# A change to a kernel

A Trainium2 kernel in raw Bass. Each change is traced through the code before it is run; then its result is given, and at the end why.

## The inputs

From the reference program:

~~~python
D_MODEL = 1024
BATCH = 1
SEQ = 256
DEPTH = 4
N_MIXERS = 3
HEAD_DIM = 64
N_HEADS = 12
MIX_WIDTH = N_HEADS * HEAD_DIM
N_MEM = 256
N_MEM_HEADS = 4
MEM_WIDTH = N_MEM_HEADS * HEAD_DIM
ROPE_DIM = HEAD_DIM // 4
ROPE_THETA = 500000.0
POS_OFFSET_RANGE = 8192
IDX_HEADS = 8
IDX_DIM = 64
TOPK_MAX = 256
QBLOCK_A = 64
DIL_PAIRS = ((128, 1), (512, 4), (2048, 16))
B_GROUP_HEADS = 4
B_V_DIM = MIX_WIDTH // B_GROUP_HEADS
MOBA_BLOCK = 256
MOBA_TOPK = 3
QBLOCK_C = 16
D_FF = -(-8 * D_MODEL // (3 * 256)) * 256
ALPHA = (2 * DEPTH) ** 0.25
BETA = (8 * DEPTH) ** -0.25
LN_EPS = 1e-5
WIDTH_A = 3 * MIX_WIDTH + IDX_HEADS * IDX_DIM + IDX_HEADS + IDX_DIM + MEM_WIDTH
WIDTH_BC = 3 * MIX_WIDTH + MEM_WIDTH
DEPTH_2 = 2
RW_HEADS = 8
RW_HEAD = 64
RW_DIM = RW_HEADS * RW_HEAD
RW_LORA_W = 64
RW_LORA_A = 64
RW_LORA_G = 128
RW_SPLITS = [RW_DIM, 2 * RW_DIM, 3 * RW_DIM, 3 * RW_DIM + RW_LORA_W,
             3 * RW_DIM + RW_LORA_W + RW_LORA_A]
SG_GROUPS = 4
SG_CHUNK = 128
def setup_inputs(seed=0):
    out = dict(first_inputs(seed))
    for name, value in second_inputs(seed + 1).items():
        if name != "x":
            out[name + "_2"] = value
    return out
def setup_inputs(seed=0):
    import zlib
    import numpy as np
    out = dict(_drawn_inputs(seed))
    spreads = {}
    factors = {'mem_ln_g': 8.0,
     'mem_ln_b': 5.239,
     'idx_kn_g': 6.04,
     'idx_kn_b': 8.0,
     'rw_w2_2': 8.0,
     'rw_a0_2': 2.786,
     'rw_k_k_2': 6.945,
     'rw_k_a_2': 4.851,
     'rw_gn_g_2': 8.0,
     'rw_gn_b_2': 8.0,
     'sg_ln_g_2': 8.0,
     'sg_ln_b_2': 8.0,
     'mla_q_norm_2': 8.0,
     'mla_kv_norm_2': 8.0,
     'moe_b_group_2': 8.0,
     'moe_b_expert_2': 8.0}
    for name, (base, spread) in spreads.items():
        noise = np.random.default_rng([zlib.crc32(name.encode()), seed]).standard_normal(out[name].shape)
        drawn = base * np.exp(spread * noise) if base else spread * noise
        out[name] = jnp.asarray(drawn.astype(out[name].dtype))
    for name, factor in factors.items():
        out[name] = (out[name] * factor).astype(out[name].dtype)
    return out
~~~

## The kernel

This version passes the check below. Parts that the changes do not touch are left out, as marked.

~~~python
import math
from contextlib import ExitStack, contextmanager
import numpy as np
import concourse.bass as bass
from concourse import mybir
ALU = mybir.AluOpType
ACT = mybir.ActivationFunctionType
AX = mybir.AxisListType
F32 = mybir.dt.float32
I32 = mybir.dt.int32
U32 = mybir.dt.uint32
P = 128
D = 1024
SEQ = 256
NT = SEQ // P
KD = D // P
MASKED = -1.0e30
TAKEN = -2.0e30
LN_EPS = 1e-5
DEPTH = 4
HEADS, DH = 12, 64
MIX = HEADS * DH
MEM_HEADS = 4
# ... lines 24 to 64 left out
SECOND_LAYERS = DEPTH_2
# ... lines 66 to 69 left out
FIRST_CHUNKS = (((2304, 512), (2816, 328), (0, 512), (512, 512), (1024, 512), (1536, 512), (2048, 256)), BC_CHUNKS, BC_CHUNKS)
# ... lines 71 to 124 left out
    def skip(self, k=1):
        self.n += k
    def next(self, k=1):
        self.n += k
        return self.value()
# ... lines 130 to 139 left out
def rounds(eng, count, per):
    first = {t: t.n for t in per}
# ... lines 142 to 151 left out
def build(nc, A, out):
    ctx = ExitStack()
    with ctx:
# ... lines 155 to 158 left out
        ring = ctx.enter_context(nc.sbuf_tensor("ring", [P, RING, SLOT], F32))
# ... lines 160 to 162 left out
        small = ctx.enter_context(nc.sbuf_tensor("small", [P, 128], F32))
# ... lines 164 to 177 left out
        xT = at(0, KD, SEQ)
        mixT = at(2048, KD, SEQ)
        memT = at(4096, KD, SEQ)
# ... lines 181 to 188 left out
        ATT = QKT + 21 * SEQ + NT * 512
# ... lines 190 to 201 left out
        ki2 = at(ATT, NT, 2, DH)
# ... lines 203 to 220 left out
        PAIR = GATE + 768
# ... lines 222 to 225 left out
        spreadT = at(PAIR + 2560, NT, P)
        pair_y = at(PAIR + 2816, D)
        gathering = at(PAIR + 3840, NT, P)
        gated = at(PAIR + 4096, NT, P)
        moe_sum = at(2048, NT, D)
# ... lines 231 to 278 left out
        bn = small[:, 32:56].rearrange("p (t f) -> p t f", t=NT)
        mean_var = small[:, 56:60].rearrange("p (t f) -> p t f", t=NT)
# ... lines 281 to 291 left out
        lin = psum("lin", 4)
        trp = psum("trp", 2)
        sco = psum("sco", 2)
# ... lines 295 to 297 left out
        proj_done = sem("proj_done")
# ... lines 299 to 307 left out
        pair_turned, pair_PT_done = sem("pair_turned"), sem("pair_PT_done")
# ... lines 309 to 311 left out
        unit_PT_done, unit_summed, unit_stored = sem("unit_PT_done"), sem("unit_summed"), sem("unit_stored")
# ... lines 313 to 317 left out
        pair_out, combined, y_added = sem("pair_out"), sem("combined"), sem("y_added")
# ... lines 319 to 335 left out
        dve_step = sem("dve_step")
        root_asked, root_done = sem("root_asked"), sem("root_done")
# ... lines 338 to 366 left out
        def _(sp):
# ... lines 368 to 380 left out
            def load_chunk(w, c, n, per=4):
                K = w.shape[0]
# ... lines 383 to 570 left out
        def _(pe):
# ... lines 572 to 583 left out
            t_y = Tally(y_added)
            t_taken = Tally(y_taken)
            t_selected, t_out = Tally(selected), Tally(pair_out)
# ... lines 587 to 590 left out
            pairs_done = [0]
# ... lines 592 to 599 left out
            def mm(o, lhsT, rhs, start=True, stop=True):
                return nc.tensor.matmul(o, lhsT, rhs, start=start, stop=stop)
# ... lines 602 to 665 left out
            def linear_chunk(srcT, K, n, after_each=None, fresh=False):
                kt = K // P
                per = min(4, kt)
                pair = 2 * (lin_items[0] % 2)
                lin_items[0] += 1
                if t_proj.due():
                    pe.wait_ge(proj_done, t_proj.value())
                for k0 in range(0, kt, per):
                    s = slot()
                    w = ring[:, s, 0:per * n].rearrange("p (k n) -> p k n", k=per)
                    for t in range(NT):
                        if fresh and (k0 == 0 or t == NT - 1):
                            await_transposes(0 if k0 else (3, 1)[t])
                        for k in range(per):
                            last = mm(lin[:, pair + t, 0:n], srcT[:, k0 + k, t * P:(t + 1) * P], w[:, k, :],
                                      start=k0 + k == 0, stop=k0 + k == kt - 1)
                        if t == NT - 1:
                            last.then_inc(slots_used, 1)
                        if after_each is not None:
                            after_each()
# ... lines 686 to 688 left out
            def next_memory_kv(between):
# ... lines 690 to 692 left out
                if t_proj.due():
                    pe.wait_ge(proj_done, t_proj.value())
# ... lines 695 to 703 left out
            def transposes(pieces, free_slots=0):
                b = tr_items[0] % 2
                tr_items[0] += 1
                if t_tr.due():
                    pe.wait_ge(tr_done, t_tr.value())
                for j, src in enumerate(pieces):
                    ins = nc.tensor.transpose(trp[0:src.free_size(), b, j * P:(j + 1) * P], src, ident[:, :])
                    if j == len(pieces) - 1:
                        ins.then_inc(tr_full, 1)
                    elif free_slots:
                        ins.then_inc(slots_used, 1)
                        free_slots -= 1
                assert not free_slots
# ... lines 717 to 745 left out
            def cross_values(h, layer):
                pe.wait_ge(pt_done, t_pt.next())
                for b in range(2):
                    if t_pv.due():
                        pe.wait_ge(pv_done, t_pv.value())
                    for k in range(NT):
                        if layer and h >= 2:
                            v = xa_late_v[:, k, 256 * (h - 2) + P * b:256 * (h - 2) + P * b + P]
                        else:
# ... lines 755 to 761 stand in the diff
                    j = base + i
                    parts, _, causal_pair = pairs[i]
# ... lines 764 to 774 left out
                def turn(i):
                    j = base + i
                    causal_pair = pairs[i][2]
                    for e in range(2):
                        pe.wait_ge(pair_exps, 2 * j + e + 1)
                        if i > 0:
                            pe.wait_ge(pair_PT_done, 2 * (j - 1) + e + 1)
# ... lines 782 to 786 left out
                def values(i):
                    j = base + i
                    _, v, causal_pair = pairs[i]
# ... lines 790 to 797 stand in the diff
                            c = turned_columns(k, causal_pair)
                            lo = at_column + SEQ - (c.stop - c.start)
                            for e in range(2):
                                last = mm(bank[64 * e:64 * e + 64, lo:at_column + SEQ], weights[e][k] if weights else ones[:, :],
                                          pair_PT[j % 2][:, e, c], start=k == 0, stop=k == NT - 1)
                    last.then_inc(pair_summed, 1)
# ... lines 804 to 817 stand in the diff
                def qk(qb, kb):
                    return [[(qkT[64 * e:64 * e + 64, qb, :], qkT[64 * e:64 * e + 64, kb, :])] for e in range(2)]
                def columns_of(source, lo):
                    return [[source[:, k, lo + 64 * e:lo + 64 * e + 64] for k in range(NT)] for e in range(2)]
                pairs = [(qk(b, 6 + b), columns_of(proj, 1536 + P * b), True) for b in range(HEADS // 2)]
                mem_pairs = [(qk(17 + b, 19 + b), columns_of(mkv, 256 + P * b), False) for b in range(MEM_HEADS // 2)]
                return pairs, mem_pairs
            def unit_scores():
                await_transposes()
                for n, (u, g) in enumerate(UNIT_ITEMS):
# ... lines 828 to 835 left out
                    yield
# ... lines 837 to 842 stand in the diff
                        last = nc.tensor.transpose(trp[:, e, to:to + P], unit_P[u][:, e, lo:lo + P], ident[:, :])
                    last.then_inc(unit_turned, 1)
            def unit_values(u, banks, proj):
                pe.wait_ge(unit_PT_done, 2 * u + 2)
                flat = banks.rearrange("p a b -> p (a b)")
                for j in range(4):
                    for k in range(NT):
                        c = turned_columns(k, True)
                        for e in range(2):
                            v = 1536 + 192 * (2 * u + e) + 64 * j
                            last = mm(flat[64 * e:64 * e + 64, SEQ * (j + 1) - (c.stop - c.start):SEQ * (j + 1)],
                                      proj[:, k, v:v + 64] if j < 3 else ones[:, :], unit_PT[:, e, c], start=k == 0, stop=k == NT - 1)
                last.then_inc(unit_summed, 1)
            def ffn(second_tile=None):
# ... lines 857 to 898 left out
                for u in range(FFN_UNITS):
# ... lines 900 to 903 left out
                    if u == 0:
                        pe.wait_ge(proj_done, t_proj.n + 2)
# ... lines 906 to 932 left out
            def linear_columns(srcT, chunks, between=None, inside=None, fresh=False):
                for c in range(chunks):
                    pair = 2 * (lin_items[0] % 2)
                    lin_items[0] += 1
                    if t_proj.due():
                        pe.wait_ge(proj_done, t_proj.value())
# ... lines 939 to 1115 left out
            def mla():
# ... lines 1117 to 1167 left out
                pairs = []
# ... lines 1169 to 1172 left out
                first = attend_pairs(pairs)
                output_linear(mixT, stored={b: (pair_stored, first + 1 + b) for b in range(KD)})
            def memory_attention(layer):
# ... lines 1176 to 1184 left out
                def first_scores():
                    pe.wait_ge(proj_done, t_proj.n + 1)
# ... lines 1187 to 1189 left out
                first = t_pv.n + 4
                for h in range(0, XA_HEADS, 2):
                    for n in range(2):
                        cross_turn(h + n)
                    if h == 0:
                        pe.wait_ge(proj_done, t_proj.n + 2)
# ... lines 1196 to 1200 left out
            def next_values():
# ... lines 1202 to 1204 left out
                if t_proj.due():
                    pe.wait_ge(proj_done, t_proj.value())
# ... lines 1207 to 1219 left out
            def moe(layer):
# ... lines 1221 to 1254 left out
                def expert_parts(k):
                    parts = []
                    for _ in range(TOGETHER):
# ... lines 1258 to 1261 left out
                def gather():
                    pe.wait_ge(selected, t_selected.next())
                    for half in range(2):
                        for k in range(4):
                            for t in range(NT):
                                last = mm(trp[:, banks[half], k * P:(k + 1) * P], moe_x[:, t, half, k, :], gathering[:, t, :],
                                          start=t == 0, stop=t == NT - 1)
# ... lines 1269 to 1274 stand in the diff
                        else:
                            for s in last_slots:
                                pe.wait_ge(slot_full[s], full[s].next(16))
                        for f in range(2):
                            for r, s in zip(expert_rows, last_slots):
                                wd = slot_rows(s).rearrange("p (k n) -> p k n", k=2)
                                ins = mm(lin[r, n, :], pair_hT[:, 2 + f, r], wd[:, f, n * 512:(n + 1) * 512], start=False, stop=f == 1)
                                if n + f == 2:
# ... lines 1283 to 1288 stand in the diff
                    last.then_inc(combined, 1)
                pe.wait_ge(x_ordered, layer + 1)
                gather()
                t_y.skip(NT)
                for i in range(ROUNDS):
# ... lines 1294 to 1303 left out
                    if i:
                        pe.wait_ge(pair_out, t_out.next())
# ... lines 1306 to 1319 left out
                    if i:
                        pe.wait_ge(y_added, t_y.next())
                        t_y.skip(1)
                    elif values_ahead(layer):
                        pe.wait_ge(proj_done, t_proj.n + 2)
# ... lines 1325 to 1343 left out
                    if i == 0:
                        pe.wait_ge(overflow_known, layer + 1)
# ... lines 1346 to 1355 stand in the diff
                            for slots, lo in (((0, 1), 0), ((2, 3), SEQ)):
                                for k in range(KD):
                                    wk = ring[:, slots[k // 4], :].rearrange("p (k n) -> p k n", k=4)
                                    last = mm(sco[:, 0, lo:lo + SEQ], wk[:, k % 4, f * P:(f + 1) * P], xT[:, k, :],
# ... lines 1360 to 1363 left out
                        for f in range(4):
                            wd = ring[:, 4 + f // 2, :].rearrange("p (k n) -> p k n", k=2)
                            for t in range(NT):
                                for n in range(2):
                                    last = mm(lin[:, 2 * t + n, :], rest_hT[:, f, t * P:(t + 1) * P], wd[:, f % 2, n * 512:(n + 1) * 512],
# ... lines 1369 to 1379 stand in the diff
                if t:
# ... lines 1381 to 1383 left out
            for layer in range(FIRST_LAYERS):
                kind = kind_of(layer)
                proj = projA if kind == 0 else projBC
                width = WIDTH_A if kind == 0 else WIDTH_BC
                widths = [n for _, n in FIRST_CHUNKS[kind]]
                if layer == 0:
                    memory_left = memory_columns()
                    for c, n in enumerate(widths[:3]):
                        linear_chunk(xT, D, n, (lambda: next(memory_left)) if c == 2 else None, c == 0)
# ... lines 1393 to 1395 left out
                    linear(memT, D, 512, True)
                else:
                    await_transposes()
                    linear_by_tile(xT, D, widths[:2], lambda: x_columns(1, 1))
                    linear_chunk(xT, D, widths[2])
                qm = width - MEM_HEADS * DH
                def memory_heads():
                    transposes([proj[:, t, qm + b * P:qm + (b + 1) * P] for b in range(2) for t in range(NT)])
                    transposes([mkv[:, t, b * P:(b + 1) * P] for b in range(2) for t in range(NT)])
                def sequence_head(b0):
                    transposes([proj[:, t, (b0 + b) * P:(b0 + b + 1) * P] for b in range(2) for t in range(NT)])
                def sequence_heads():
                    pe.wait_ge(rope_done, t_rope.next())
# ... lines 1409 to 1436 stand in the diff
                            for step in range(2):
# ... lines 1438 to 1445 left out
                            yield
                if kind == 0:
                    hold(2)
                    pe.wait_ge(rope_done, t_rope.next())
# ... lines 1450 to 1465 stand in the diff
                elif kind == 1:
                    linear_chunk(xT, D, widths[3])
                    for _ in sequence_heads():
                        pass
                    pe.wait_ge(proj_done, t_proj.n + 2)
                    memory_heads()
                    score_units()
                else:
# ... lines 1474 to 1480 stand in the diff
                pairs, mem_pairs = first_block_pairs(kind, proj)
                t_taken.skip(NT)
                if kind == 1:
                    hold(1)
# ... lines 1485 to 1492 stand in the diff
                else:
                    first = attend_pairs(mem_pairs + pairs, last_chunk)
                    output_linear(mixT, 0, order=(0, 1, 2, 3, 6, 7, 4, 5),
                                  stored={b: (pair_stored, first + 1 + (b + 2 if b < 6 else b - 6)) for b in range(KD)})
# ... lines 1497 to 1503 left out
            for layer in range(SECOND_LAYERS):
# ... lines 1505 to 1520 left out
                if layer + 1 < SECOND_LAYERS:
                    even_lin()
                    pe.wait_ge(y_added, t_y.n - 1)
# ... lines 1524 to 1530 left out
        def _(act):
# ... lines 1532 to 1540 left out
            pairs_done = [0]
# ... lines 1542 to 1545 left out
            def evacuate_chunks(K, chunks, dst):
                for lo, n in chunks:
                    act.wait_ge(slots_used, used.next(max(1, K // 512)))
                    pair = 2 * (lin_items[0] % 2)
                    lin_items[0] += 1
                    proj_items[0] += 1
                    nc.scalar.activation(dst[:, :, lo:lo + n], lin[:, pair:pair + 2, 0:n],
                                         ACT.Copy).then_inc(proj_done, 1)
# ... lines 1554 to 1567 left out
            def attend_pairs(kinds, between=None):
                base, count = pairs_done[0], len(kinds)
                pairs_done[0] += count
                def exps(i, e):
                    j, causal_pair = base + i, kinds[i]
                    act.wait_ge(pair_maxima, 2 * j + e + 1)
                    if not causal_pair and j >= 3:
                        act.wait_ge(pair_turned, 2 * (j - 3) + 2)
                    for t in range(NT):
                        c = logit_columns(t, causal_pair)
                        p = pair_P[j % 3][:, e, c]
                        last = nc.scalar.activation(p, p if causal_pair else logit_bank(j, e)[:, c], ACT.Exp, bias=pair_max[:, j % 3, e, t:t + 1],
                                                    scale=-1.0 if causal_pair else 1.0)
                    last.then_inc(pair_exps, 1)
                def turned(i, e):
                    j = base + i
                    act.wait_ge(pair_turned, 2 * j + e + 1)
                    if j >= 2:
                        act.wait_ge(pair_summed, j - 1)
                    n = turned_columns(NT - 1, kinds[i]).stop
                    nc.scalar.activation(pair_PT[j % 2][:, e, 0:n], trp[:, e, 0:n], ACT.Copy).then_inc(pair_PT_done, 1)
                for e in range(2):
                    exps(0, e)
                if between is not None:
                    between()
                for i in range(count):
                    for e in range(2):
                        if i + 1 < count:
                            exps(i + 1, e)
                        turned(i, e)
# ... lines 1598 to 1772 left out
            def moe(layer):
# ... lines 1774 to 1791 left out
                if values_ahead(layer):
                    even_lin()
                    act.wait_ge(slots_used, used.next(2))
                    act.wait_ge(y_added, NT)
                    lin_items[0] += 1
                    proj_items[0] += 1
                    nc.scalar.activation(kept_v, lin[:, 0:2, :], ACT.Copy).then_inc(proj_done, 1)
                for i in range(ROUNDS):
# ... lines 1800 to 1805 left out
                    nc.scalar.activation(spreadT.rearrange("p a b -> p (a b)"), trp[:, banks[1], 0:NT * P], ACT.Copy).then_inc(tr_done, 1)
                    if i + 1 < ROUNDS:
                        gathered()
                    if i == ROUNDS - 1:
                        act.wait_ge(lin_full, t_lin.next())
                        nc.scalar.activation(pair_y[:, 0:512], lin[:, 0, :], ACT.Copy).then_inc(pair_out, 1)
                        act.wait_ge(slots_used, used.next(2 * TOGETHER))
                        nc.scalar.activation(pair_y[:, 512:D], lin[:, 1, :], ACT.Copy).then_inc(pair_out, 1)
                        break
                    act.wait_ge(slots_used, used.next(2 * TOGETHER))
                    nc.scalar.activation(pair_y, lin[:, 0:2, :].rearrange("p a b -> p (a b)"), ACT.Copy).then_inc(pair_out, 1)
# ... lines 1817 to 1819 left out
                if values_ahead(layer):
                    act.wait_ge(proj_done, proj_items[0])
# ... lines 1822 to 1830 left out
            for layer in range(FIRST_LAYERS):
                kind = kind_of(layer)
                proj = projA if kind == 0 else projBC
                chunks = FIRST_CHUNKS[kind]
# ... lines 1835 to 1847 left out
                def sequence_heads(blocks=range(0, 12, 2)):
                    for b in blocks:
                        evacuate_transposes(qkT[:, b:b + 2, :], scale=DH ** -0.5 if b < 6 else 1.0)
                def last_chunk():
                    evacuate_chunks(D, chunks[-1:], proj)
                mem_pairs = [False] * (MEM_HEADS // 2)
                if kind == 0:
                    used.skip(1)
                    for b in (12, 14):
# ... lines 1857 to 1871 stand in the diff
                    evacuate_chunks(D, chunks[3:4], proj)
                    sequence_heads()
                    memory_heads()
                    unit_exponents(0)
                    evacuate_chunks(D, chunks[4:5], proj)
# ... lines 1877 to 1879 left out
                    attend_pairs(mem_pairs)
                    unit_turns(1)
# ... lines 1882 to 1890 stand in the diff
                columns(xT)
# ... lines 1892 to 1896 left out
                columns(xT)
            for layer in range(SECOND_LAYERS):
# ... lines 1899 to 1903 left out
                tile_columns(xT, 0)
# ... lines 1905 to 1919 left out
        def _(pool):
# ... lines 1921 to 1924 left out
            with rounds(pool, ROOTS // 2, {asked: 2}):
                for b in range(2):
                    pool.wait_ge(root_asked, asked.next())
                    nc.gpsimd.tensor_tensor(root_out[:, b, :], root_in[:, b, :], root_power, ALU.pow).then_inc(root_done, 1)
        @block.vector
        def _(dve):
# ... lines 1931 to 1938 left out
            t_root = Tally(root_done)
            t_gm, t_gm_done = Tally(gm_full), Tally(gm_done)
            t_y = Tally(y_added)
            t_taken = Tally(y_taken)
            t_combined, t_selection = Tally(combined), Tally(selection_used)
            root_items = [0]
            pairs_done = [0]
# ... lines 1946 to 1958 left out
            def ask_root(v, op, c, scale=None):
                b, n = root_items[0] % 2, v.shape[1]
                root_items[0] += 1
                if scale is None:
                    V.tensor_scalar(root_in[:, b, 0:n], v, c, None, op).then_inc(root_asked, 1)
                else:
                    V.tensor_scalar(root_in[:, b, 0:n], v, scale, c, ALU.mult, op).then_inc(root_asked, 1)
                return root_out[:, b, 0:n]
            def rsqrt(v, op, c):
                answer = ask_root(v, op, c)
                dve.wait_ge(root_done, t_root.next())
# ... lines 1970 to 1977 left out
            def scaled(rows, t, s, dst=None):
                dst = rows if dst is None else dst
                V.bn_aggr(mean_var[:, t, :], bn[:, t, :]).then_inc(dve_step, 1)
                dve.wait_ge(dve_step, t_step.next())
                rstd = ask_root(mean_var[:, t, 1:2], ALU.add, LN_EPS)
                V.scalar_tensor_tensor(dst[:, t, :], rows[:, t, :], mean_var[:, t, 0:1], ring[:, s, 0:D], ALU.subtract, ALU.mult).then_inc(dve_step, 1)
                dve.wait_ge(dve_step, t_step.next())
                dve.wait_ge(root_done, t_root.next())
# ... lines 1986 to 2045 left out
            def add_groups(u):
                dve.wait_ge(unit_exps, u + 1)
                first, second, third = [[unit_P[u][:, :, unit_columns(t, g)] for t in range(NT)] for g in range(3)]
# ... lines 2049 to 2055 left out
            def store_unit(u, banks):
# ... lines 2057 to 2060 left out
                V.tensor_tensor(mixT[:, 3 * u:3 * u + 3, :], flat[:, 0:3 * SEQ].rearrange("p (j q) -> p j q", j=3),
                                unit_rinv.unsqueeze(1).to_broadcast([P, 3, SEQ]), ALU.mult).then_inc(unit_stored, 1)
                dve.wait_ge(unit_stored, u + 1)
            def attend_pairs(masks, blocks, between=None):
                base, count = pairs_done[0], len(masks)
                pairs_done[0] += count
                def maxima(i):
                    j, mask = base + i, masks[i]
                    dve.wait_ge(pair_logits, j + 1)
                    if j >= 3:
                        dve.wait_ge(pair_turned, 2 * (j - 3) + 2)
                    for e in range(2):
                        if mask is None:
                            ins = V.tensor_reduce(pair_max[:, j % 3, e, :], logit_bank(j, e).rearrange("p (t k) -> p t k", t=NT), AX.X, ALU.max,
                                                  negate=True)
                        else:
                            for t in range(NT):
                                c = logit_columns(t, True)
                                ins = V.tensor_tensor_reduce(pair_P[j % 3][:, e, c], logit_bank(j, e)[:, c], mask[:, t, 0:P * (t + 1)], -1.0, -3 * MASKED,
                                                             ALU.add, ALU.min, pair_max[:, j % 3, e, t:t + 1])
                        ins.then_inc(pair_maxima, 1)
                def store(i):
                    j = base + i
                    bank = lin[:, 2 + j % 2, :]
                    dve.wait_ge(pair_summed, j + 1)
                    V.reciprocal(pair_rinv, bank[:, SEQ:2 * SEQ]).then_inc(dve_step, 1)
                    dve.wait_ge(dve_step, t_step.next())
# ... lines 2088 to 2096 stand in the diff
                    if i > 0:
                        store(i - 1)
                store(count - 1)
            def cross_attention():
                def maxima(h):
                    dve.wait_ge(logit_full, t_logit.next())
                    V.tensor_reduce(negmax[:, h % 2, :], sco[:, h % 2, :].rearrange("p (t k) -> p t k", t=NT), AX.X, ALU.max, negate=True).then_inc(smax_done, 1)
# ... lines 2104 to 2133 left out
            def select_keys():
                for t in range(NT):
# ... lines 2136 to 2140 left out
                    V.tensor_scalar(dsa_mask[:, t, :], idx_score[:, t, :], TAKEN, 1.0, ALU.is_equal, ALU.subtract).then_inc(dve_step, 1)
# ... lines 2142 to 2151 left out
            def centre_and_scale(v, sq, n, eps):
# ... lines 2153 to 2158 left out
                V.tensor_tensor(v, v, spread(s, n), ALU.subtract).then_inc(dve_step, 1)
# ... lines 2160 to 2168 left out
            def mixer_ab():
# ... lines 2170 to 2314 left out
                for t in range(NT):
# ... lines 2316 to 2365 left out
                    pairs = lambda a: a.rearrange("p (h o d) -> p h o d", o=2, d=64)
# ... lines 2367 to 2412 left out
            def route(layer):
# ... lines 2414 to 2425 left out
                for t in range(NT):
# ... lines 2427 to 2438 left out
                    V.tensor_tensor(router[:, t, 10:11], top8[:, t, 1:2], top8[:, t, 0:1], ALU.subtract).then_inc(vec_for_act, 1)
# ... lines 2440 to 2446 left out
                e2, total, norm, first, second = [router[:, :, c:c + 1] for c in (11, 9, 12, 13, 14)]
# ... lines 2448 to 2464 left out
            def gate_columns():
                first, second = [router[:, :, c:c + 1] for c in (13, 14)]
# ... lines 2467 to 2477 left out
            def moe(layer):
# ... lines 2479 to 2486 left out
                def add_combined():
                    for t in (1, 0):
                        dve.wait_ge(combined, t_combined.next())
                        dve.wait_ge(y_added, t_y.next())
                        V.tensor_tensor(moe_sum[:, t, :], moe_sum[:, t, :], lin[:, 2 * (1 - t):2 * (1 - t) + 2, :].rearrange("p a b -> p (a b)"),
                                        ALU.add).then_inc(y_added, 1)
# ... lines 2493 to 2496 left out
                for t in (1, 0):
                    V.tensor_scalar(moe_sum[:, t, :], x[:, t, :], ALPHA_2, None, ALU.mult).then_inc(y_added, 1)
# ... lines 2499 to 2513 left out
                for s in expert_slots(place[0], held_slots(layer)):
# ... lines 2515 to 2520 stand in the diff
                    for t in range(NT):
                        ins = V.scalar_tensor_tensor(late_gates[:, t, :], place_of[:, t, 0:EXPERTS], float(PLACES), gates[:, t, 0:EXPERTS], ALU.is_ge, ALU.mult)
                    ins.then_inc(rest_added[layer], 1)
                    with rounds(dve, EXPERTS, {t_rest_silu: 4, t_output: 1, t_added: 1}) as i:
# ... lines 2525 to 2529 left out
                        for t in range(NT):
                            ins = V.scalar_tensor_tensor(moe_sum[:, t, :], lin[:, 2 * t:2 * t + 2, :].rearrange("p a b -> p (a b)"),
                                                         late_gates[:, t, bass.ds(i, 1)], moe_sum[:, t, :], ALU.mult, ALU.add)
                        ins.then_inc(rest_added[layer], 1)
                    dve.wait_ge(rest_added[layer], t_added.next())
                if layer + 1 < SECOND_LAYERS:
                    passed(2)
# ... lines 2537 to 2566 stand in the diff
            V.memset(ones[:, :], 1.0).then_inc(dve_step, 1)
            dve.wait_ge(dve_step, t_step.next())
# ... lines 2569 to 2591 left out
            V.tensor_scalar(rope_tmp[:, 0, 0:32], rope_tmp[:, 0, 0:32], ROUND, None, ALU.subtract).then_inc(dve_step, 1)
# ... lines 2593 to 2600 left out
            for layer in range(FIRST_LAYERS):
                kind = kind_of(layer)
                proj = projA if kind == 0 else projBC
# ... lines 2604 to 2614 left out
                if kind == 0:
                    dve.wait_ge(proj_done, t_proj.next(kv_ahead + 2))
# ... lines 2617 to 2619 left out
                    for t in range(NT):
                        ki = proj[:, t, 2824:2888]
                        V.tensor_scalar(proj[:, t, 2816:2824], proj[:, t, 2816:2824], (IDX_HEADS * DH) ** -0.5, None, ALU.mult)
                        V.bn_stats(bn[:, t, 0:6], ki).then_inc(dve_step, 1)
                        dve.wait_ge(dve_step, t_step.next())
                        V.bn_aggr(mean_var[:, t, :], bn[:, t, 0:6]).then_inc(dve_step, 1)
                        dve.wait_ge(dve_step, t_step.next())
                        rstd = rsqrt(mean_var[:, t, 1:2], ALU.add, LN_EPS)
                        V.scalar_tensor_tensor(ki, ki, mean_var[:, t, 0:1], ring[:, s, 0:DH], ALU.subtract, ALU.mult).then_inc(dve_step, 1)
                        dve.wait_ge(dve_step, t_step.next())
                        V.scalar_tensor_tensor(ki, ki, rstd, ring[:, s, DH:2 * DH], ALU.mult, ALU.add).then_inc(dve_step, 1)
# ... lines 2631 to 2640 left out
                    dve.wait_ge(proj_done, t_proj.next(3 + 1 - kv_ahead))
# ... lines 2642 to 2644 left out
                else:
                    dve.wait_ge(proj_done, t_proj.next(kv_ahead + 3))
# ... lines 2647 to 2704 left out
~~~

## The check

Each version is built for the chip and then run in the instruction-level simulator with its race detector on. The run must end, and the outputs must be finite and agree with the reference within bounds. A version can fail by a data race, a semaphore race, a deadlock, NaN or inf, wrong values, a read of memory that it has not written, or a refusal by the build. The simulator fills memory that was never written with NaN and refuses most reads of bytes that still belong to an earlier tile. The race detector takes semaphore waits and drains, with what follows from them, as order. Queue order serves between TensorE's matmuls and transposes, except in the row-tile case below; on another engine it does not order a compute instruction's write after an earlier compute instruction's read, whatever the distance. It also counts as data races, when nothing orders them, two engines on one PSUM bank and 32-partition quadrant, reads included; two matmuls from different row tiles of one tiling mode into one bank and quadrant; and two Pool instructions in which different Q7 cores both read or both write the same 16 partitions, the cores being counted from each operand's start partition. A wait on an engine's compute instruction covers its earlier compute instructions. Most reads of SBUF or PSUM bytes last written under another tensor's name are refused, padding included.

## Change 1, to the kernel above

~~~diff
--- before.py
+++ after.py
@@ -755,7 +755,7 @@
                             v = xa_v[:, k, 256 * h + P * b:256 * h + P * b + P]
                         last = mm(cross_bank(h, b), v, PT[:, h % 2, k, :], start=k == 0, stop=k == NT - 1)
                     last.then_inc(pv_full, 1)
-            def attend_pairs(pairs, between=None, banks_free=None):
+            def attend_pairs(pairs, between=None, behind_logits=None, banks_free=None, behind_turns=None):
                 base, count = pairs_done[0], len(pairs)
                 pairs_done[0] += count
                 def logits(i):
@@ -790,8 +790,10 @@
                     pe.wait_ge(pair_PT_done, 2 * j + 2)
                     if j >= 2:
                         pe.wait_ge(pair_stored, j - 1)
-                    if i == 0 and banks_free is not None:
-                        banks_free()
+                    if i == 0:
+                        pe.wait_ge(proj_done, t_proj.n + 2)
+                        if banks_free is not None:
+                            banks_free()
                     bank = lin[:, 2 + j % 2, :]
                     for at_column, weights in ((0, v), (SEQ, None)):
                         for k in range(NT):
@@ -804,14 +806,18 @@
                 logits(0)
                 if between is not None:
                     between()
-                pe.wait_ge(proj_done, t_proj.n + 2)
+                pe.wait_ge(proj_done, t_proj.n + (1 if between is not None else 2))
                 logits(1)
+                if behind_logits is not None:
+                    behind_logits()
                 for i in range(count):
                     turn(i)
                     if i + 2 < count:
                         logits(i + 2)
                     if i > 0:
                         values(i - 1)
+                if behind_turns is not None:
+                    behind_turns()
                 values(count - 1)
                 return base
             def first_block_pairs(kind, proj):
@@ -837,6 +843,8 @@
             def turn_unit(u):
                 pe.wait_ge(unit_added, u + 1)
                 for e in range(2):
+                    if u:
+                        pe.wait_ge(pair_PT_done, 2 * pairs_done[0] + e - 1)
                     for t, k in key_blocks(True):
                         lo = unit_columns(t, 0).start + k * P
                         to = turned_columns(k, True).stop - SEQ + t * P
@@ -1269,6 +1277,7 @@
                         last.then_inc(tr_full, 1)
                 def last_outputs():
                     last_slots = [next(next_slot) for _ in range(TOGETHER)]
+                    unread(4)
                     for n in range(2):
                         if n == 0:
                             pe.wait_ge(first_half_loaded, 16 * TOGETHER * (layer + 1))
@@ -1283,6 +1292,16 @@
                                     ins.then_inc(slots_used, 1)
                         if n == 0:
                             ins.then_inc(lin_full, 1)
+                            unread(1)
+                            pe.wait_ge(pair_out, t_out.next())
+                            combine_half(0)
+                        unread(1)
+                def unread(n):
+                    for _ in range(n):
+                        mm(sco[:, 0, :], memT[:, 0, 0:P], memT[:, 0:2, :].rearrange("p a b -> p (a b)"))
+                def combine_half(n):
+                    for t in (1, 0):
+                        mm(lin[:, 2 * (1 - t) + n, :], spreadT[:, t, :], pair_y[:, n * 512:(n + 1) * 512]).then_inc(combined, 1)
                 def combine(t):
                     for n in range(2):
                         last = mm(lin[:, 2 * (1 - t) + n, :], spreadT[:, t, :], pair_y[:, n * 512:(n + 1) * 512])
@@ -1346,10 +1365,10 @@
                         overflow = pe.value_load(ints[0:1, 16 + layer:17 + layer], min_val=0, max_val=1)
                 tr_items[0] += 4 * ROUNDS
                 t_tr.skip(4 * ROUNDS)
-                pe.wait_ge(pair_out, t_out.next(2))
+                pe.wait_ge(pair_out, t_out.next())
                 t_loaded, t_hidden, t_added = Tally(rest_loaded[layer]), Tally(rest_hidden[layer]), Tally(rest_added[layer])
                 with pe.If(overflow):
-                    pe.wait_ge(y_added, t_y.n)
+                    pe.wait_ge(y_added, t_y.n + 2)
                     with rounds(pe, EXPERTS, {t_loaded: 96, t_hidden: 4, t_added: 1}):
                         pe.wait_ge(rest_loaded[layer], t_loaded.next(96))
                         for f in range(4):
@@ -1369,11 +1388,7 @@
                                               start=f == 0, stop=f == 3)
                         last.then_inc(rest_output[layer], 1)
                     pe.wait_ge(rest_added[layer], t_added.next())
-                for n in range(2):
-                    if n == 0:
-                        pe.wait_ge(y_added, t_y.n)
-                    for t in (1, 0):
-                        mm(lin[:, 2 * (1 - t) + n, :], spreadT[:, t, :], pair_y[:, n * 512:(n + 1) * 512]).then_inc(combined, 1)
+                combine_half(1)
                 t_y.skip(2 * NT)
             pe.wait_ge(x_loaded, 16 * 2)
             for t in range(NT):
@@ -1409,28 +1424,36 @@
                     for b0 in range(0, 12, 2):
                         sequence_head(b0)
                         yield
+                def heads_behind_first():
+                    yield
+                    for _ in range(3):
+                        next(heads_left)
+                        yield
                 def memory_heads_inside():
+                    next(scores_left)
                     yield
                     pe.wait_ge(proj_done, memory_ready)
                     memory_heads()
                     yield
                 def heads_inside():
                     pe.wait_ge(rope_done, t_rope.next())
-                    sequence_head(0)
-                    sequence_head(2)
-                    yield
+                    for b0 in (0, 4):
+                        sequence_head(b0)
+                        sequence_head(b0 + 2)
+                        yield
                     pe.wait_ge(proj_done, memory_ready)
                     memory_heads()
                     yield
-                    for b0 in (4, 8):
-                        sequence_head(b0)
-                        sequence_head(b0 + 2)
-                        yield
+                    sequence_head(8)
+                    sequence_head(10)
+                    yield
                 def score_units():
                     scores_left = unit_scores()
                     linear_chunk(xT, D, widths[4], lambda: next(scores_left))
                     linear_chunk(xT, D, widths[5], lambda: next(scores_left, None))
                 def index_scores():
+                    transposes([ki2[:, t, :, :].rearrange("p a d -> p (a d)") for t in range(NT)])
+                    yield
                     await_transposes()
                     for t in range(NT):
                         for h in range(0, IDX_HEADS, 4):
@@ -1450,16 +1473,14 @@
                     for b0 in range(0, 4, 2):
                         transposes([proj[:, t, 2304 + (b0 + b) * P:2304 + (b0 + b + 1) * P] for b in range(2) for t in range(NT)],
                                    1 if b0 == 0 else 0)
-                    transposes([ki2[:, t, :, :].rearrange("p a d -> p (a d)") for t in range(NT)])
                     memory_ready = t_proj.n + 2
                     scores_left = index_scores()
-                    linear_chunk(xT, D, widths[3], lambda: next(scores_left, None))
+                    linear_chunk(xT, D, widths[3], lambda: next(scores_left))
                     memory_left = memory_heads_inside()
                     linear_chunk(xT, D, widths[4], lambda: next(memory_left, None))
-                    linear_chunk(xT, D, widths[5])
                     heads_left = sequence_heads()
-                    for _ in range(3):
-                        next(heads_left)
+                    first_heads = heads_behind_first()
+                    linear_chunk(xT, D, widths[5], lambda: next(first_heads))
                     linear_chunk(xT, D, widths[6], lambda: next(heads_left, None))
                     pe.wait_ge(dots_done, t_dots.n + 2)
                     last_chunk = None
@@ -1474,7 +1495,8 @@
                     linear_chunk(xT, D, widths[3])
                     memory_ready = t_proj.n + 2
                     heads_left = heads_inside()
-                    linear_chunk(xT, D, widths[4], lambda: next(heads_left))
+                    next(heads_left)
+                    linear_chunk(xT, D, widths[4], lambda: next(heads_left, None))
                     def last_chunk():
                         linear_chunk(xT, D, widths[5])
                 await_transposes()
@@ -1485,8 +1507,8 @@
                     turn_unit(0)
                     pe.wait_ge(proj_done, t_proj.n + 2)
                     pe.wait_ge(unit_masked, len(UNIT_ITEMS))
-                    first = attend_pairs(mem_pairs, lambda: unit_values(0, lin[:, 2:4, :], proj), lambda: pe.wait_ge(unit_stored, 1))
-                    turn_unit(1)
+                    first = attend_pairs(mem_pairs, behind_logits=lambda: unit_values(0, lin[:, 2:4, :], proj),
+                                         banks_free=lambda: pe.wait_ge(unit_stored, 1), behind_turns=lambda: turn_unit(1))
                     unit_values(1, sco[:, :, :], proj)
                     output_linear(mixT, 1, order=UNIT_ORDER, placed=UNIT_ORDER, loads=3,
                                   stored={b: (unit_stored, b // 3 + 1) if b < 6 else (pair_stored, first + b - 5) for b in range(KD)})
@@ -1857,15 +1879,18 @@
                         evacuate_transposes(qkT[:, b:b + 2, :])
                     evacuate_transposes(qkT[:, 16:17, :])
                     for n in range(NT * IDX_HEADS // 2):
+                        if n == 6:
+                            evacuate_chunks(D, chunks[3:4], proj)
                         act.wait_ge(dots_full, t_dots.next())
                         if t_added.due():
                             act.wait_ge(score_added, t_added.value())
                         nc.scalar.activation(idx_relu[:, n % 2, :, :].rearrange("p o k -> p (o k)"), sco[:, n % 2, :],
                                              ACT.Relu).then_inc(dots_done, 1)
-                    evacuate_chunks(D, chunks[3:4], proj)
                     memory_heads()
-                    evacuate_chunks(D, chunks[4:6], proj)
-                    sequence_heads()
+                    evacuate_chunks(D, chunks[4:5], proj)
+                    sequence_heads((0, 2, 4))
+                    evacuate_chunks(D, chunks[5:6], proj)
+                    sequence_heads((6, 8, 10))
                     last_chunk()
                     attend_pairs(mem_pairs + [True] * (HEADS // 2))
                 elif kind == 1:
@@ -1882,9 +1907,9 @@
                     used.skip(1)
                 else:
                     evacuate_chunks(D, chunks[3:4], proj)
-                    sequence_heads((0, 2))
+                    sequence_heads((0, 2, 4, 6))
                     memory_heads()
-                    sequence_heads((4, 6, 8, 10))
+                    sequence_heads((8, 10))
                     evacuate_chunks(D, chunks[4:5], proj)
                     attend_pairs(mem_pairs + [True] * (HEADS // 2), last_chunk)
                 used.skip(4 + 1)
@@ -2088,9 +2113,9 @@
                     V.tensor_tensor(mixT[:, blocks[i], :], bank[:, 0:SEQ], pair_rinv, ALU.mult).then_inc(pair_stored, 1)
                     dve.wait_ge(pair_stored, j + 1)
                 maxima(0)
+                maxima(1)
                 if between is not None:
                     between()
-                maxima(1)
                 for i in range(count):
                     if i + 2 < count:
                         maxima(i + 2)
@@ -2515,6 +2540,16 @@
                     if s < RING:
                         ring_fill[s] += 16
                 place[0] += ROUNDS * PIECES
+                def half_added(t, h):
+                    dve.wait_ge(combined, t_combined.next())
+                    dve.wait_ge(y_added, t_y.next())
+                    half = moe_sum[:, t, h * 512:(h + 1) * 512]
+                    V.tensor_tensor(half, half, lin[:, 2 * (1 - t) + h, :], ALU.add).then_inc(y_added, 1)
+                def half_measured(t, h):
+                    V.bn_stats(bn[:, t, h * 6:h * 6 + 6], moe_sum[:, t, h * 512:(h + 1) * 512]).then_inc(dve_step, 1)
+                    dve.wait_ge(dve_step, t_step.next())
+                for t in (1, 0):
+                    half_added(t, 0)
                 t_rest_silu, t_output, t_added = Tally(rest_silu[layer]), Tally(rest_output[layer]), Tally(rest_added[layer])
                 with dve.If(overflow):
                     dve.wait_ge(y_added, t_y.n + 2)
@@ -2537,30 +2572,32 @@
                     dve.wait_ge(act_for_vec, t_act.next())
                 s = own_slot(2)
                 rstd = {}
-                for h in range(2):
+                dve.wait_ge(y_added, t_y.n + 2)
+                for t in (1, 0):
+                    half_measured(t, 0)
+                for t in (1, 0):
+                    half_added(t, 1)
+                    dve.wait_ge(y_added, t_y.n + 2)
+                    half_measured(t, 1)
+                    V.bn_aggr(mean_var[:, t, :], bn[:, t, :]).then_inc(dve_step, 1)
+                    dve.wait_ge(dve_step, t_step.next())
+                    rstd[t] = ask_root(mean_var[:, t, 1:2], ALU.add, LN_EPS)
+                t_y.skip(2)
+                def centred(t):
+                    V.scalar_tensor_tensor(x[:, t, :], moe_sum[:, t, :], mean_var[:, t, 0:1], ring[:, s, 0:D],
+                                           ALU.subtract, ALU.mult).then_inc(dve_step, 1)
+                    dve.wait_ge(dve_step, t_step.next())
+                if layer + 1 < SECOND_LAYERS:
                     for t in (1, 0):
-                        dve.wait_ge(combined, t_combined.next())
-                        dve.wait_ge(y_added, t_y.next())
-                        half = moe_sum[:, t, h * 512:(h + 1) * 512]
-                        V.tensor_tensor(half, half, lin[:, 2 * (1 - t) + h, :], ALU.add).then_inc(y_added, 1)
-                        dve.wait_ge(y_added, t_y.n + 2)
-                        V.bn_stats(bn[:, t, h * 6:h * 6 + 6], half).then_inc(dve_step, 1)
-                        dve.wait_ge(dve_step, t_step.next())
-                        if h == 1:
-                            V.bn_aggr(mean_var[:, t, :], bn[:, t, :]).then_inc(dve_step, 1)
-                            dve.wait_ge(dve_step, t_step.next())
-                            rstd[t] = ask_root(mean_var[:, t, 1:2], ALU.add, LN_EPS)
-                t_y.skip(2)
-                for t in (1, 0):
-                    ins = V.scalar_tensor_tensor(x[:, t, :], moe_sum[:, t, :], mean_var[:, t, 0:1], ring[:, s, 0:D], ALU.subtract, ALU.mult)
-                ins.then_inc(dve_step, 1)
-                dve.wait_ge(dve_step, t_step.next())
-                dve.wait_ge(root_done, t_root.next(2 if layer + 1 < SECOND_LAYERS else 1))
-                if layer + 1 < SECOND_LAYERS:
+                        centred(t)
+                    dve.wait_ge(root_done, t_root.next(2))
                     for t in range(NT):
                         V.scalar_tensor_tensor(x[:, t, :], x[:, t, :], rstd[t], ring[:, s, D:2 * D], ALU.mult, ALU.add).then_inc(ln_done, 1)
                 else:
+                    centred(1)
+                    dve.wait_ge(root_done, t_root.next())
                     V.scalar_tensor_tensor(x[:, 1, :], x[:, 1, :], rstd[1], ring[:, s, D:2 * D], ALU.mult, ALU.add).then_inc(ln_done, 1)
+                    centred(0)
                     dve.wait_ge(root_done, t_root.next())
                     for lo in (0, 512):
                         V.scalar_tensor_tensor(x[:, 0, lo:lo + 512], x[:, 0, lo:lo + 512], rstd[0], ring[:, s, D + lo:D + lo + 512], ALU.mult, ALU.add).then_inc(ln_done, 1)
~~~

### Trace

1. Hunks in order.
 - PE `attend_pairs`: new `behind_logits`, `behind_turns`. The wait `proj_done >= t_proj.n + 2` moves into `values(0)`, and `logits(1)` waits for `+1` when `between` is given.
 - `turn_unit(1)`: adds `pair_PT_done` waits (trp banks 0 and 1).
 - `last_outputs`: dummy matmuls `unread` into sco bank 0, an earlier `pair_out` wait, and `combine_half(0)` into lin banks 0 and 2.
 - Overflow branch: `y_added` target rises by 2. The tail becomes `combine_half(1)` (banks 1 and 3), and its `y_added` wait goes.
 - Kind 0: the ki2 transposes move into `index_scores`, and the first three heads move into chunk 5's calls. Kind 2: heads 0 to 6 move ahead of memory heads. Kind 1: `unit_values(0)` goes after `logits(1)`, `turn_unit(1)` before the last `values`.
 - ACT: evacuation orders follow. DVE: `maxima(1)` precedes `between`. The moe tail splits into `half_added` and `half_measured`, and the final norm becomes `centred`.

2. Kind 0 generators: do the yields match the calls? `linear_chunk` with K=1024 has kt=8, per=4, so 2 × 2 = 4 calls. `index_scores` now yields once for ki2 and 4 times for (t, h-group): 5. Chunk 3 takes ki2 and groups 0, 1, 2. `memory_heads_inside` takes group 3 in chunk 4 by `next(scores_left)`. No StopIteration arises. `heads_behind_first` has 4 yields for 4 calls.

3. Does ACT's order fit? Each group gives two `dots_full` items, 8 in all. Six are issued by the end of chunk 3, whose `slots_used` comes before group 2. ACT takes items 0 to 5, `if n == 6` evacuates chunk 3, then items 6 and 7. PE's chunk 4 start waits only for the tally two items back, before chunk 3, so there is no cycle. ki2 is still evacuated before the dots: `evacuate_transposes(qkT[:, 16:17, :])`. Heads 0, 2, 4 follow chunk 4 on ACT, chunk 5 follows them, then 6, 8, 10. PE issues the heads in the same order.

4. Can `rope_done` inside chunk 5 block for ever? DVE waits `kv_ahead + 2`, then `3 + 1 - kv_ahead` projections: chunks 0 and 1, then 2, 3, 4 with the memory projection. Chunk 4 is evacuated on ACT without anything from chunk 5. That wait resolves.

5. Kind 2 order. The first `next(heads_left)` gives heads 0, 2. Chunk 4's calls give 4, 6; memory; 8, 10; then the `None` default. ACT evacuates chunk 3, then (0, 2, 4, 6), memory, (8, 10), chunk 4. The orders match, and `memory_ready` covers chunk 3, which ACT evacuates first.

6. Kind 2, `logits(1)` with `+1`: may it overwrite a lin pair not yet evacuated? `+2` meant every projection; `+1` leaves the last chunk pending. `logit_bank` is left out. Chunks alternate through `pair = 2 * (lin_items[0] % 2)`. If the last chunk sits in banks 2 and 3, only `values(0)`, which writes `lin[:, 2 + j % 2, :]`, needs it, and it now waits for `+2`. The `layer == 0` branch prints the in-layer `linear(memT, ...)`, and the other branch starts chunk 0 directly. Six chunks from an even start put chunk 5 in pair 2, chunk 4 in pair 0. The starting parity is in left-out lines. No printed line contradicts it.

7. Kind 1: does `behind_turns` make a cycle? By then `pairs_done` includes this call. With J the total, the last pair's target is 2(J-1)+e+1 = 2J+e-1, exactly the added wait. ACT's last `turned` meets it and then runs `unit_turns(1)`. `unit_added >= 2` must come from DVE before its `store(count - 1)`. ACT's unit exponents precede its `attend_pairs`, but DVE's caller is left out, so this cannot be decided from print.

8. DVE `maxima(1)` before `between`: PE issues `logits(1)` before `behind_logits`, so `pair_logits` arrives before `unit_summed` is required. `turn(0)` writes trp only after `unit_values(0)` waited `unit_PT_done >= 2`, so unit 0's trp reads are over. `values(0)` still waits `unit_stored >= 1`.

9. `unread`: operands are SBUF F32, `[128,128]` and `[128,512]`, and the output is one 2 KiB bank. memT is an input of the memory projection, already written. Is sco bank 0 still being read? `last_outputs` multiplies `pair_hT[:, 2 + f, r]` with no hidden wait inside, so those waits lie before the call and cover the hidden reads that fed it. Later sco writes are also TensorE's. By the Trainium skill's tensor-engine page, matmuls complete in program order. `unread` and `combine_half` are bound before the loop calls `last_outputs`.

10. `combine_half(0)`: bank 0 was copied by ACT into `pair_y[:, 0:512]` before the awaited `pair_out`, and the same wait covers ACT's earlier `spreadT`. Meanwhile `n == 1` accumulates in bank 1; the PSUM page of the Trainium skill makes the zero region one bank, so bank 1's bits survive.

11. Banks 2 and 3 were read by DVE's previous `add_combined` for t=0. The removed wait was `pe.wait_ge(y_added, t_y.n)`. In the loop PE waits only for the t=1 add, then `t_y.skip(1)`. What else orders the t=0 add? PE's later wait for the second hidden parts covers it if DVE issues their products after `add_combined`. Those DVE lines are left out, as is PE's stretch before `last_outputs`. This remains the weakest point, but no printed line shows it open.

12. Counts with R rounds. `y_added` gets 2 + 2(R-1) + 4 = 2R+4. PE reaches 2R, then skips 4. DVE reaches 2(R-1)+4, then skips 2: 2R+4. Overflow's PE target `t_y.n + 2` = 2R+2 is the two h=0 adds, which DVE issues before its `If`. PE consumes one `pair_out` inside and one after, as `next(2)` did. The four `combined` increments keep the order (1,0),(0,0),(1,1),(0,1).

13. DVE tail: with overflow, `half_measured(t, 0)` runs after `rest_added` is awaited; otherwise after `y_added >= t_y.n + 2`. Each second half is awaited before its `bn_stats`. `centred` waits `dve_step` before the rstd multiply. On the last layer, root 1 is awaited before row 1 and root 2 before row 0, in the order asked.

14. Weighing: generator lengths, ACT orders and tallies all close. The riskiest new access is `combine_half(0)` on bank 2. Banks 0 and 1 close with `pe.wait_ge(pair_out, t_out.next())`; bank 2 rests on the hidden-part ordering. If a fault exists, a PSUM data race there or in kind 2's `logits(1)` comes first. The forecast is a pass.

Verdict before the run: it passes the check (chance of passing: 69 in 100).

### Result

The version failed with a data race.

~~~text
PsumBankConflict: PSUM bank conflict (core 0): PE WRITE(lin) and the earlier DVE READ(lin) both use PSUM bank 2, partitions 0-31, and nothing orders them: the earlier instruction is DVE instruction #1195 and engine PE is only synchronized with DVE instructions through #1194.
Prior Instruction I-14047 : DVE TensorTensor wait:S[y_added]>=14 out=[dt.float32@arena_set+2048:[[25600, 128], [1, 1024]]] in=[dt.float32@arena_set+2048:[[25600, 128], [1, 1024]], dt.float32@lin_set+1024:[[2048, 128], [1, 1024]]] op=AluOpType.add  update:S[y_added]++1
Current Instruction I-8152 :  PE Matmult out=[dt.float32@lin_set+1024:[[2048, 128], [1, 512]]] in=[dt.float32@arena_set+9728:[[25600, 128], [1, 512]], dt.float32@arena_set+9472:[[25600, 128], [1, 128]]] start_tensor_calc=True stop_tensor_calc=True tile_size=(128, 128) tile_position=(0, 0)  update:S[combined]++1
~~~

## Trying a fix

Step 11 names this gap. DVE #1195, waiting `y_added` >= 14, is the t=0 add reading banks 2 and 3; its own increment makes 16. PE, ordered only through #1194, writes bank 2 in `combine_half(0)`. The dropped `y_added` wait must precede that call.

~~~diff
--- before.py
+++ after.py
@@ -1295,4 +1295,5 @@
                             unread(1)
                             pe.wait_ge(pair_out, t_out.next())
+                            pe.wait_ge(y_added, t_y.n)
                             combine_half(0)
                         unread(1)
~~~

After the last round's `t_y.next()` and `skip(1)`, `t_y.n` is 2R and counts the t=0 add. The wait covers bank 2, and queue order carries it to bank 3 in `combine_half(1)`. Tallies stay unchanged. The add needs only products already issued, likely with `last_outputs` called after the skip, so a deadlock is unlikely. A hidden fault in the later tail or the second layer is the main remaining risk. Chance of passing: 82 in 100.

The patched version passed the check.

The run confirms that the restored wait closes the reported conflict; the version was not run on a chip. It cures the fault. "Must precede that call" is too strong: in `for t in (1, 0)` only the second matmul writes bank 2. The patch also holds the t=1 matmul behind DVE's t=0 add, which bank 0 does not need. That `last_outputs` is called after `skip(1)` rests on left-out lines. No run tested the other hunks alone.

## Why change 1 failed

PE may not write a PSUM bank in a 32-partition quadrant where an earlier VectorE read of that bank is not ordered before the write. Before the change, `pe.wait_ge(y_added, t_y.n)` protected these matmuls. The rule comes from the check; the PSUM page of the Trainium skill agrees that the chip does not arbitrate and that such an overlap raises `PSUM_COLLISION` and mostly gives the reader wrong data. A run on a chip could be spoiled in the same way; none was made.

The trace in hindsight. Step 11 went wrong. It found the right bank, the right reader and the removed `pe.wait_ge(y_added, t_y.n)`, and noted that "In the loop PE waits only for the t=1 add, then `t_y.skip(1)`." It then let an order that it could not see, through PE's wait for hidden parts, replace a wait that the diff visibly deletes. On the printed lines, no wait on the ordinary path reaches 2R before the bank 2 write.

Step 12 helped to hide this. "PE reaches 2R" is true of the tally only: the last of those counts comes from `skip`, which waits for nothing. Step 14's "tallies all close" therefore proves no order. Step 14 also rests bank 2 on the hidden-part ordering, which did not cover the read, and its forecast of a pass was false. Step 10's `pair_out` is raised by ACT's first `pair_y` copy of the last round, whose printed wait there is on `lin_full`; it closes bank 0 against ACT, not bank 2 against DVE.

The second suspicion, step 6's `logits(1)` in kind 2, is unchanged in the patched version, which passed, so the simulator did not object to it.

To carry over. When a change moves PSUM-writing matmuls earlier and drops the semaphore wait in front of them, find for each bank and quadrant written a remaining order, from a wait or from what follows from one, that covers the last access by another engine. A `skip` on a tally keeps the count right but orders nothing.
